# A change to a kernel

A Trainium2 kernel in Tile. Each change is traced through the code before it is run; then its result is given, and at the end why.

## The reference

~~~python
import math
import jax, jax.numpy as jnp
from jax import lax
import numpy as np
D_MODEL = 1024
BATCH = 1
SEQ = 2048
DEPTH = 1
HG_HEADS = 4
HG_KDIM = 128
HG_VDIM = 128
HG_WIDTH = HG_HEADS * HG_KDIM
CHUNK = 32
LRU_WIDTH = 512
LRU_BLOCKS = 8
LRU_BLOCK_DIM = LRU_WIDTH // LRU_BLOCKS
CONV_WIDTH = 4
LRU_C = 8.0
D_MIX = HG_WIDTH + LRU_WIDTH
D_IN = 4 * HG_WIDTH + 2 * LRU_WIDTH
D_FF = -(-8 * D_MODEL // (3 * 256)) * 256
EPS = 1e-6
kernel_name = 'hybrid_hgrn2_rglru_parallel_heads'
def rms_norm(x, w):
    xf = x.astype(jnp.float32)
    y = xf * lax.rsqrt(jnp.mean(xf * xf, axis=-1, keepdims=True) + EPS)
    return (y * w.astype(jnp.float32)).astype(x.dtype)
def hgrn2_mix(q, f_logit, i, g, lb, norm_w):
    B, S, _ = q.shape
    out_dtype = q.dtype
    qf = jax.nn.silu(q.astype(jnp.float32))
    f = lb + (1.0 - lb) * jax.nn.sigmoid(f_logit.astype(jnp.float32))
    log_f = jnp.log(f)
    k = 1.0 - f
    v = i.astype(jnp.float32)
    n_chunks = S // CHUNK
    def to_chunks(t, d):
        return t.reshape(B, n_chunks, CHUNK, HG_HEADS, d).transpose(1, 0, 3, 2, 4)
    qc, kc, gc, vc = to_chunks(qf, HG_KDIM), to_chunks(k, HG_KDIM), to_chunks(log_f, HG_KDIM), to_chunks(v, HG_VDIM)
    causal = jnp.tril(jnp.ones((CHUNK, CHUNK), dtype=bool))
    def step(state, xs):
        q_, k_, lg, v_ = xs
        b = jnp.cumsum(lg, axis=-2)
        b_last = b[..., -1:, :]
        q_dec = q_ * jnp.exp(b)
        k_dec = k_ * jnp.exp(-b)
        scores = jnp.where(causal, jnp.einsum('bhtk,bhsk->bhts', q_dec, k_dec), 0.0)
        o = jnp.einsum('bhts,bhsv->bhtv', scores, v_) + jnp.einsum('bhtk,bhkv->bhtv', q_dec, state)
        k_state = k_ * jnp.exp(b_last - b)
        new_state = jnp.exp(b_last)[..., 0, :, None] * state + jnp.einsum('bhsk,bhsv->bhkv', k_state, v_)
        return new_state, o
    state0 = jnp.zeros((B, HG_HEADS, HG_KDIM, HG_VDIM), jnp.float32)
    _, o = lax.scan(step, state0, (qc, kc, gc, vc))
    o = o.transpose(1, 0, 3, 2, 4).reshape(B, S, HG_HEADS, HG_VDIM)
    o = o * lax.rsqrt(jnp.mean(o * o, axis=-1, keepdims=True) + EPS) * norm_w.astype(jnp.float32)
    o = o * jax.nn.silu(g.astype(jnp.float32).reshape(B, S, HG_HEADS, HG_VDIM))
    return o.reshape(B, S, HG_WIDTH).astype(out_dtype)
def rglru_mix(xb, gate_b, conv_w, conv_b, wa, ba, wx, bx, a_param):
    B, S, W = xb.shape
    out_dtype = xb.dtype
    x_pad = jnp.pad(xb, ((0, 0), (CONV_WIDTH - 1, 0), (0, 0)))
    xc = conv_b + sum(x_pad[:, tap:tap + S] * conv_w[tap] for tap in range(CONV_WIDTH))
    xc = xc.astype(jnp.float32)
    xblk = xc.reshape(B, S, LRU_BLOCKS, LRU_BLOCK_DIM)
    r = jax.nn.sigmoid(jnp.einsum('bsnd,nde->bsne', xblk, wa.astype(jnp.float32)).reshape(B, S, W) + ba)
    ig = jax.nn.sigmoid(jnp.einsum('bsnd,nde->bsne', xblk, wx.astype(jnp.float32)).reshape(B, S, W) + bx)
    log_a = -LRU_C * r * jax.nn.softplus(-a_param.astype(jnp.float32))
    a = jnp.exp(log_a)
    b_in = jnp.sqrt(-jnp.expm1(2.0 * log_a)) * (ig * xc)
    def combine(lhs, rhs):
        a1, b1 = lhs
        a2, b2 = rhs
        return a1 * a2, a2 * b1 + b2
    _, h = lax.associative_scan(combine, (a, b_in), axis=1)
    y = h * jax.nn.gelu(gate_b.astype(jnp.float32), approximate=True)
    return y.astype(out_dtype)
def setup_inputs(seed: int = 0) -> dict:
    key = jax.random.key(seed)
    ks = jax.random.split(key, 20)
    f32 = jnp.float32
    nrm = lambda k, shape, scale: (jax.random.normal(k, shape, f32) * scale)
    s_lru = jax.random.uniform(ks[12], (DEPTH, LRU_WIDTH), f32, 0.9, 0.999) ** (1.0 / LRU_C)
    return {
        'x': nrm(ks[0], (BATCH, SEQ, D_MODEL), 1.0),
        'mix_norm_w': 1.0 + nrm(ks[1], (DEPTH, D_MODEL), 0.02),
        'w_in': nrm(ks[2], (DEPTH, D_MODEL, D_IN), D_MODEL ** -0.5),
        'hg_lb': nrm(ks[3], (DEPTH + 1, HG_WIDTH), 0.5),
        'hg_norm_w': 1.0 + nrm(ks[4], (DEPTH, HG_VDIM), 0.02),
        'conv_w': nrm(ks[5], (DEPTH, CONV_WIDTH, LRU_WIDTH), CONV_WIDTH ** -0.5),
        'conv_b': nrm(ks[6], (DEPTH, LRU_WIDTH), 0.02),
        'lru_wa': nrm(ks[7], (DEPTH, LRU_BLOCKS, LRU_BLOCK_DIM, LRU_BLOCK_DIM), LRU_BLOCK_DIM ** -0.5),
        'lru_ba': nrm(ks[8], (DEPTH, LRU_WIDTH), 0.02),
        'lru_wx': nrm(ks[9], (DEPTH, LRU_BLOCKS, LRU_BLOCK_DIM, LRU_BLOCK_DIM), LRU_BLOCK_DIM ** -0.5),
        'lru_bx': nrm(ks[10], (DEPTH, LRU_WIDTH), 0.02),
        'lru_a': jnp.log(s_lru) - jnp.log1p(-s_lru),
        'w_out': nrm(ks[11], (DEPTH, D_MIX, D_MODEL), D_MIX ** -0.5),
        'ffn_norm_w': 1.0 + nrm(ks[13], (DEPTH, D_MODEL), 0.02),
        'w_gate_up': nrm(ks[14], (DEPTH, D_MODEL, 2 * D_FF), D_MODEL ** -0.5),
        'w_down': nrm(ks[15], (DEPTH, D_FF, D_MODEL), D_FF ** -0.5),
        'final_norm_w': 1.0 + nrm(ks[16], (D_MODEL,), 0.02),
    }
def reference(x, mix_norm_w, w_in, hg_lb, hg_norm_w, conv_w, conv_b, lru_wa, lru_ba,
              lru_wx, lru_bx, lru_a, w_out, ffn_norm_w, w_gate_up, w_down, final_norm_w):
    lb_all = jnp.cumsum(jax.nn.softmax(hg_lb.astype(jnp.float32), axis=0), axis=0)
    h = x
    for l in range(DEPTH):
        xn = rms_norm(h, mix_norm_w[l])
        proj = jnp.einsum('bsd,de->bse', xn, w_in[l])
        q, f_logit, i_v, g, lru_x, lru_gate = jnp.split(
            proj, [HG_WIDTH, 2 * HG_WIDTH, 3 * HG_WIDTH, 4 * HG_WIDTH, 4 * HG_WIDTH + LRU_WIDTH], axis=-1)
        o_hg = hgrn2_mix(q, f_logit, i_v, g, lb_all[l], hg_norm_w[l])
        o_lru = rglru_mix(lru_x, lru_gate, conv_w[l], conv_b[l], lru_wa[l], lru_ba[l],
                          lru_wx[l], lru_bx[l], lru_a[l])
        mixed = jnp.concatenate([o_hg, o_lru], axis=-1)
        h = h + jnp.einsum('bse,ed->bsd', mixed, w_out[l])
        hn = rms_norm(h, ffn_norm_w[l])
        gate, up = jnp.split(jnp.einsum('bsd,df->bsf', hn, w_gate_up[l]), 2, axis=-1)
        h = h + jnp.einsum('bsf,fd->bsd', jax.nn.silu(gate) * up, w_down[l])
    return rms_norm(h, final_norm_w)
_drawn_inputs = setup_inputs
def setup_inputs(seed=0):
    import zlib
    import numpy as np
    out = dict(_drawn_inputs(seed))
    spreads = {}
    factors = {'mix_norm_w': 3.557,
     'hg_norm_w': 6.789,
     'lru_ba': 29.469,
     'lru_bx': 26.912,
     'ffn_norm_w': 11.897,
     'final_norm_w': 8.159,
     'conv_b': 3.298}
    for name, (base, spread) in spreads.items():
        noise = np.random.default_rng([zlib.crc32(name.encode()), seed]).standard_normal(out[name].shape)
        drawn = base * np.exp(spread * noise) if base else spread * noise
        out[name] = __import__('jax').numpy.asarray(drawn.astype(out[name].dtype))
    for name, factor in factors.items():
        out[name] = (out[name] * factor).astype(out[name].dtype)
    return out
~~~

## The kernel

This version passes the check below. Parts that the changes do not touch are left out, as marked.

~~~python
from contextlib import ExitStack
import concourse.bass as bass
import concourse.tile as tile
from concourse import mybir
from concourse._compat import with_exitstack
from concourse.masks import make_identity
F32 = mybir.dt.float32
F32R = mybir.dt.float32r
AF = mybir.ActivationFunctionType
ALU = mybir.AluOpType
P = 128
SEQ = 2048
D = 1024
# ... lines 14 to 16 left out
DFF = 2816
NF = DFF // P
EPS = 1e-6
T = 1024
CW = 512
NC = T // CW
TPC = CW // P
NTT = T // P
SUB = 32
NPAIR = NF // 2
# ... lines 27 to 29 left out
def hybrid_layer(ctx: ExitStack, tc: tile.TileContext, x, x_t, norm_w, cols, w_in, gate_w, w_out, w_gu, w_down, out):
    nc = tc.nc
    const = ctx.enter_context(tc.tile_pool(name="const", bufs=1))
    sb = ctx.enter_context(tc.tile_pool(name="sb", bufs=1))
    small = ctx.enter_context(tc.tile_pool(name="small", bufs=2))
    psp = ctx.enter_context(tc.tile_pool(name="ps", bufs=4, space=bass.MemoryType.PSUM))
    dram = ctx.enter_context(tc.tile_pool(name="dram", bufs=1, space=bass.MemoryType.DRAM))
    def f(t):
        return t.bitcast(F32)
    def page(nm, dt=F32):
        return sb.tile([P, CW], dt, tag="pg", name=nm, bufs=16)
    def xin(nm):
        return sb.tile([P, CW], F32, tag="xin", name=nm, bufs=4)
    def block(nm, dt=F32R):
        return sb.tile([P, 4, CW], dt, tag="bt", name=nm, bufs=14)
    def wslot(nm, shape=(P, D)):
        return sb.tile(list(shape), F32R, tag="w", name=nm, bufs=9)
    def rawt(nm, shape=(P, D)):
        return sb.tile(list(shape), F32, tag="raw", name=nm, bufs=3)
    def late(nm):
        return sb.tile([P, CW], F32, tag="late", name=nm, bufs=5)
    def bank(nm):
        return psp.tile([P, CW], F32, tag="mm", name=nm)
    def aux(nm):
        return psp.tile([P, CW], F32, tag="aux", name=nm)
# ... lines 55 to 89 left out
    def parameters():
# ... lines 91 to 107 left out
        v.tensor_scalar(out=omlb, in0=lb, scalar1=-1.0, scalar2=1.0, op0=ALU.mult, op1=ALU.add)
# ... lines 109 to 114 left out
        v.tensor_scalar(out=zr, in0=ze, scalar1=2.0, scalar2=None, op0=ALU.add)
# ... lines 116 to 119 left out
        for c in (13.0, 11.0, 9.0, 7.0, 5.0, 3.0):
            v.scalar_tensor_tensor(out=zp, in0=zp, scalar=1.0 / c, in1=zs2, op0=ALU.add, op1=ALU.mult)
        v.scalar_tensor_tensor(out=zp, in0=zp, scalar=1.0, in1=zs, op0=ALU.add, op1=ALU.mult)
        v.tensor_scalar(out=zr, in0=za, scalar1=-1.0, scalar2=0.0, op0=ALU.mult, op1=ALU.max)
        v.scalar_tensor_tensor(out=zr, in0=zp, scalar=2.0, in1=zr, op0=ALU.mult, op1=ALU.add)
        v.tensor_scalar(out=msp, in0=zr, scalar1=8.0, scalar2=None, op0=ALU.mult)
        v.tensor_scalar(out=nmsp, in0=zr, scalar1=-8.0, scalar2=None, op0=ALU.mult)
        return lb, omlb, nomlb, msp, nmsp, gwh, gwl
    class Stream:
        def __init__(self, specs):
            self.specs, self.made, self.next = specs, {}, 0
# ... lines 131 to 137 stand in the diff
            self.made[i] = (hi, lo)
        def take(self, n=1):
            res = []
            for i in range(self.next, self.next + n):
                if i not in self.made:
                    self.emit(i)
                res.append(self.made.pop(i))
            self.next += n
            return res
        def ahead(self, n):
# ... lines 148 to 151 left out
    for half in range(2):
        for s in range(24):
            specs.append((w_in[s], f"in{half}_{s}"))
        for c in range(NC):
            for s in range(8):
                specs.append((w_out[s], f"o{half}_{c}_{s}"))
    ws = Stream(specs)
    def wvec(i, nm):
        t = rawt(nm)
        nc.sync.dma_start(out=t, in_=norm_w[i].partition_broadcast(P))
        return t
# ... lines 163 to 171 left out
    def split(dst, src, scale=None):
        if scale is None:
            nc.scalar.copy(out=dst[0], in_=src)
            v.tensor_tensor(out=dst[1], in0=src, in1=f(dst[0]), op=ALU.subtract)
        else:
            nc.scalar.activation(out=dst[0], in_=src, func=AF.Copy, scale=scale)
            v.scalar_tensor_tensor(out=dst[1], in0=src, scalar=scale, in1=f(dst[0]), op0=ALU.mult, op1=ALU.subtract)
    def act_tile(nm):
        return [[block(f"{nm}_{s}{n}") for n in range(2)] for s in range(2)]
    def part(xt, s, k, ts=slice(0, CW)):
        return xt[s][k // 4][:, k % 4, ts]
    def transposed(tt, n, src, nm):
        ps = aux("tp_%s_%d" % (nm, n))
# ... lines 185 to 187 left out
    def transpose_in(dst, tt, n, src, nm, scale=None):
        split([dst[s][n][:, :, tt * P : (tt + 1) * P] for s in range(2)], transposed(tt, n, src, nm), scale)
    def feat_mm(w, xt, nm):
        ps = bank(nm)
        whi, wlo = w
        for k in range(KT):
            hi, lo = part(xt, 0, k), part(xt, 1, k)
# ... lines 195 to 199 left out
    def tok_mm(w4, xt, tt, nm):
        ps = bank(nm)
        tsl = slice(tt * P, (tt + 1) * P)
        for k in range(KT):
            whi, wlo = w4[k // 2]
            ks = slice((k % 2) * CW, (k % 2 + 1) * CW)
            hi, lo = part(xt, 0, k, tsl), part(xt, 1, k, tsl)
# ... lines 207 to 210 left out
    def hg_pre(h, psq, psf, nm):
# ... lines 212 to 236 left out
        G = small.tile([P, TPC, 4], F32, tag="G", name="G" + nm)
# ... lines 238 to 244 left out
        QI, W = page("QI" + nm), page("W" + nm)
        qv, ev, nv, iv, wv = q5(sq), q5(eb), q5(nx), q5(QI), q5(W)
# ... lines 247 to 269 left out
        W, Wy, K, KU, G = (st[k] for k in ("W", "Wy", "K", "KU", "G"))
# ... lines 271 to 363 left out
        for tt in range(TPC):
# ... lines 365 to 391 left out
    def norm_steps(half, c):
        o = half * T + c * CW
        box = {}
        def stat(tt):
            nm = f"x{half}_{c}_{tt}"
            if tt == 0:
                box["dg"], box["pbc"] = late(f"dg{half}_{c}"), aux(f"tpb{half}_{c}")
            dg, pbc = box["dg"], box["pbc"]
            rs = rstd_of(load_x(half, c, tt, nm), nm)
            ts = slice(tt * P, (tt + 1) * P)
            nc.gpsimd.tensor_scalar(out=dg[:, ts], in0=ident, scalar1=rs, scalar2=None, op0=ALU.mult)
            nc.tensor.matmul(pbc[:, ts], lhsT=ones.broadcast_to([P, P]), rhs=dg[:, ts], start=True, stop=True)
        def apply(k):
            if k == 0:
                box["xn"] = act_tile(f"xn{half}_{c}")
            p = xin(f"xk{half}_{c}_{k}")
            nc.sync.dma_start(out=p, in_=x_t[k * P : (k + 1) * P, o : o + CW])
            v.scalar_tensor_tensor(
                out=p, in0=p, scalar=par[:, C_NW + k : C_NW + k + 1], in1=box["pbc"], op0=ALU.mult, op1=ALU.mult
            )
            split([part(box["xn"], s, k) for s in range(2)], p)
        return box, [lambda tt=tt: stat(tt) for tt in range(TPC)], [lambda k=k: apply(k) for k in range(KT)]
    def tt_(out, a, b, op, e=None):
# ... lines 415 to 510 stand in the diff
            n = len(names)
            hi, lo = (wslot(f"wgu{'hl'[z]}{i}_{self.nm}", (P, 2, CW)) for z in range(2))
            split((hi[:, 0:n, :], lo[:, 0:n, :]), self.raw.pop(i)[:, 0:n, :])
            for u, name in enumerate(names):
                self.op[name] = hi[:, u, :], lo[:, u, :]
    def product(ps, w, b, first):
        for k in range(4):
            ks = slice(k * P, (k + 1) * P)
            hi, lo = b[0][:, k, :], b[1][:, k, :]
            for n, (s, x) in enumerate(((0, hi), (1, hi), (0, lo))):
                nc.tensor.matmul(
                    ps, lhsT=w[s][:, ks], rhs=x, start=first and k + n == 0, stop=k == 3 and n == 2, skip_group_check=not first
                )
    quads = [(half, j, m) for half in range(2) for j in range(NPAIR) for m in range(2)]
    made = {}
    def sums(q):
        if q < len(quads) and q not in made:
            half, j, m = quads[q]
            made[q] = Sums(q % NQ, f"{half}_{j}_{m}")
        return made.get(q)
    def sums_start(q):
        s = sums(q)
# ... lines 533 to 545 stand in the diff
            end = stop and half == 0
            for i, name in enumerate(ORDER):
                product(dst[name], s.op.pop(name), bops[name], name in ("p1", "p5", "p2"))
                if name == "p1":
                    e1 = page("e1" + nm)
                    nc.scalar.copy(out=e1, in_=ba)
                elif name == "p5":
                    e5 = page("e5" + nm)
                    nc.scalar.copy(out=e5, in_=bb)
                elif name == "p6":
                    e2 = page("e2" + nm)
                    nc.scalar.copy(out=e2, in_=ba)
                elif name == "p3":
                    tt_(e2, e2, bb, ADD)
# ... lines 560 to 562 left out
                    else:
                        tt_(e2, e2, sg12, MUL)
                        a21 = e2
                elif name == "p7":
                    tt_(e5, e5, ba, ADD)
# ... lines 568 to 570 left out
                    else:
                        v.scalar_tensor_tensor(out=e5, in0=e5, scalar=-1.0, in1=sg22, op0=MUL, op1=MUL)
                        a22 = e5
                elif name == "p2":
                    tt_(e1, e1, bc_, ADD)
# ... lines 576 to 578 left out
                    else:
                        tt_(e1, e1, sg11, MUL)
                        a11 = e1
                else:
                    if m == 0:
                        sg21 = page("sg21" + nm)
# ... lines 585 to 659 stand in the diff
            sums_f[half, g] = small.tile([P, 4], F32, tag="sf", name=f"sf{half}_{g}", bufs=8)
        ss = sums_f[half, g]
        junk = late(f"jf{half}_{g}_{n}")
# ... lines 663 to 669 stand in the diff
            rs = ss[:, 2:3]
            v.scalar_tensor_tensor(out=rs, in0=ss[:, 0:1], scalar=EPS, in1=ss[:, 1:2], op0=ADD, op1=ADD)
            nc.gpsimd.tensor_tensor(out=rs, in0=rs, in1=mhalf[:, 0:1], op=ALU.pow)
        else:
            rs = rstd_of(hp, f"f{half}_{g}")
        for n in range(2):
            nsl = slice(n * CW, (n + 1) * CW)
            v.scalar_tensor_tensor(out=hp[n], in0=hp[n], scalar=rs, in1=fin[g][:, nsl], op0=MUL, op1=MUL)
            nc.sync.dma_start(out=out[r0 : r0 + P, nsl], in_=hp[n])
    fin = {}
    DORDER = ("p1", "p2", "p6", "p5", "p3", "p7", "p4")
# ... lines 681 to 729 stand in the diff
                seq[s][0].fetch(seq[s][1])
        def make(s, part):
# ... lines 732 to 738 stand in the diff
        fetch(1)
        for tt in range(TPC):
            residual_load(half, hp, tt, 0)
        for s, (gr, i) in enumerate(seq):
            name, nm = DORDER[i], gr.nm
            end = gr is groups[-1]
            if name in ("p1", "p5"):
                ma = [bank(f"pda{name[1]}_{tt}_{nm}") for tt in range(TPC)]
            elif name in ("p6", "p7"):
                mb = [aux(f"pdb{name[1]}_{tt}_{nm}") for tt in range(TPC)]
            ps_ = mb if name in ("p6", "p7", "p4") else ma
            a, w = gr.a.pop(name), gr.w.pop(name)
            first = name in ("p1", "p6", "p5", "p7")
            for tt in range(TPC):
                tsl = slice(tt * P, (tt + 1) * P)
                ps = ps_[tt]
                for q in range(gr.n):
                    ahi, alo = (a[q // 2][z][:, q % 2, tsl] for z in range(2))
                    whi, wlo = (w[z][:, q, :] for z in range(2))
                    for n, (x, y) in enumerate(((ahi, whi), (ahi, wlo), (alo, whi))):
                        nc.tensor.matmul(
                            ps, lhsT=x, rhs=y, start=first and q + n == 0, stop=q == gr.n - 1 and n == 2, skip_group_check=not first
                        )
                h00, h01 = hp[tt]
                h10, h11 = hp[TPC + tt]
                if name == "p1":
                    if tt not in u2:
                        u2[tt] = late(f"u2_{tt}_{nm}")
                        nc.scalar.copy(out=u2[tt], in_=ps)
                    else:
# ... lines 769 to 809 stand in the diff
        if half == 0:
            xt = [norm_first()]
            ws.ahead(4)
            nb, stats, applies = norm_steps(0, 1)
            for f_ in stats:
                f_()
            later = []
            lb, omlb, nomlb, msp, nmsp, gwh, gwl = parameters()
        for c in range(NC):
            if c == 1 and half == 0:
                for f_ in applies:
                    f_()
                xt.append(nb["xn"])
            xn = xt[c]
            if c == 0:
                wv = ws.take(4)
                vts = []
            vt = block(f"v{half}_{c}", F32)
            vts.append(vt)
            for tt in range(TPC):
                ps = tok_mm(wv, xn, tt, f"pv{half}_{c}_{tt}")
                nc.scalar.copy(out=vt[:, tt, :], in_=ps)
                if later:
                    later.pop(0)()
        ys = [block(f"y{half}_{c}", F32) for c in range(NC)]
        pend = []
        def run_pending():
            for p in pend:
                p.pop(0)()
            pend[:] = [p for p in pend if p]
        for s in range(8):
            i = s // 2
            ws.ahead(2)
            wa, wb = ws.take(2)
            ws.ahead(2)
            for c in range(NC):
# ... lines 846 to 849 left out
                if s % 2 == 0:
                    st = hg_pre(i, pa, pb, nm)
                    nxt = [
                        lambda i=i, st=st, c=c, nm=nm: hg_mid(i, c, st, vts[c], nm),
                        lambda i=i, st=st, c=c, nm=nm: hg_post(i, st, vts[c], nm),
                    ]
                else:
# ... lines 857 to 865 stand in the diff
            for tt in range(TPC):
                ps = tok_mm(wg, xt[c], tt, f"pg{half}_{c}_{tt}")
                run_pending()
                sg = page(f"sg{half}_{c}_{tt}")
                nc.scalar.activation(out=sg, in_=ps, func=AF.Silu)
                v.tensor_tensor(out=vts[c][:, tt, :], in0=vts[c][:, tt, :], in1=sg, op=ALU.mult)
            mx = act_tile(f"mx{half}_{c}")
            for tt in range(TPC):
                transpose_in(mx, tt, 0, vts[c][:, tt, :], f"o{half}_{c}_{tt}", par[:, C_HN : C_HN + 1])
            for u in range(NU):
                split([part(mx, s, 4 + u) for s in range(2)], ys[c][:, u, :])
            mixes.append(mx)
        wffn = wvec(1, f"wffn{half}")
        if half == 0:
            boxes, steps = [], [[], []]
            for c in range(NC):
                nb, stats, applies = norm_steps(1, c)
# ... lines 883 to 889 stand in the diff
            for n in range(2):
                p = hp[g][n]
                v.scalar_tensor_tensor(out=p, in0=p, scalar=rs, in1=wffn[:, n * CW : (n + 1) * CW], op0=MUL, op1=MUL)
        def turn_h(half, g, hp):
            nm = f"hs{half}_{g}"
            for n in range(2):
                pt = transposed(g, n, hp[g][n], nm)
                q = late(f"ht{nm}_{n}")
                nc.scalar.copy(out=q.rearrange("p (k t) -> p k t", t=P), in_=pt)
                nc.sync.dma_start(
                    out=hn_d[half][n][:, :, g * P : (g + 1) * P].rearrange("k p t -> p k t"), in_=q.rearrange("p (k t) -> p k t", t=P)
                )
        later, turns = [], []
        for c in range(NC):
            todo = len(steps[c])
            for n in range(2):
                wo = ws.take(4)
                for tt in range(TPC):
                    g = c * TPC + tt
                    nm = f"h{half}_{g}_{n}"
                    xr = xin("xr" + nm)
                    nc.sync.dma_start(out=xr, in_=x[t0 + g * P : t0 + (g + 1) * P, n * CW : (n + 1) * CW])
                    ps = tok_mm(wo, mixes[c], tt, "po" + nm)
# ... lines 913 to 915 left out
                    if n == 1:
                        later.append(lambda half=half, g=g, wffn=wffn, hp=hp: scale_h(half, g, wffn, hp))
                        turns.append(lambda half=half, g=g, hp=hp: turn_h(half, g, hp))
                    if (n, c) != (1, 1):
                        if len(turns) > 2 or (n == 0 and turns):
                            turns.pop(0)()
                        if later:
                            later.pop(0)()
                    i = n * TPC + tt + 1
                    while steps[c] and todo - len(steps[c]) < -(-todo * i // 8):
                        steps[c].pop(0)()
                    if half == 1 and c == 1 and n == 1 and tt == 0:
                        sums_start(0)
                        sums(0).make(0)
                        sums(0).done.add(0)
        later = [lambda a=later, b=turns, i=i: ([a.pop(0)()] if a else 0, b.pop(0)() if i > 1 and b else 0) for i in range(7)]
        later = [f for a in later for f in ((lambda: None, a) if half else (a,))]
        if half == 0:
            xt = [b["xn"] for b in boxes]
        else:
            first = sums(0)
            for i in range(1, 3):
                first.make(i)
# ... lines 939 to 962 stand in the diff
    a = {k: np.asarray(t) for k, t in i.items()}
    W = 512
    def by_rows(w):
        n = w.shape[1] // W
        w = w.reshape(4, 2, P, n, W).transpose(3, 0, 2, 1, 4)
        return w.reshape(n * 4, P, D)
    def by_cols(w):
        n = w.shape[1] // P
        return w.reshape(KT, P, n, P).transpose(2, 1, 0, 3).reshape(n, P, D)
    def by_quads(w):
        t = by_cols(w).reshape(2, NPAIR, 2, P, 2, W)
        return t.transpose(2, 4, 1, 0, 3, 5).reshape(4, 2 * NPAIR, P, W)
    w = a["w_in"][0]
    q, f_, v_, g_, lx, lg = (w[:, j * W : (j + 1) * W] for j in range(6))
    units = [by_rows(v_)]
    for j in range(4):
        s = slice(j * P, (j + 1) * P)
        units += [by_cols(t[:, s]) for t in (q, f_, lx, lg)]
    units.append(by_rows(g_))
    def col(t):
        return t.reshape(-1, 4, P).transpose(2, 0, 1).reshape(P, -1)
    cols = [col(t) for t in (a["hg_lb"], a["conv_w"][0], a["conv_b"], a["lru_ba"], a["lru_bx"], a["lru_a"])]
    cols = np.concatenate(cols + [a["mix_norm_w"][0].reshape(KT, P).T, a["hg_norm_w"][0][:, None]], axis=1)
    gate_w = np.zeros((P, 2, NU, P), np.float32)
    for m, t in enumerate((a["lru_wa"][0], a["lru_wx"][0])):
# ... lines 988 to 990 left out
    return {
        "x": a["x"][0],
        "x_t": a["x"][0].T,
        "norm_w": np.stack([a["mix_norm_w"][0], a["ffn_norm_w"][0], a["final_norm_w"]]),
        "cols": cols,
        "w_in": np.concatenate(units, axis=0),
# ... lines 997 to 1003 stand in the diff
    import concourse.bacc as bacc
    from concourse.bass_utils import run_bass_kernel_spmd
    laid = _layout(inputs)
    nc = bacc.Bacc("TRN2", target_bir_lowering=False, num_devices=1, dynamic_dma_scratch_size=1024)
    arrays, args = {}, []
    for name in _INS:
        t = np.ascontiguousarray(laid[name])
        arrays["in_" + name] = t
        args.append(nc.dram_tensor("in_" + name, t.shape, mybir.dt.from_np(t.dtype), kind="ExternalInput").ap())
    o = nc.dram_tensor("out_h", (SEQ, D), mybir.dt.float32, kind="ExternalOutput").ap()
# ... lines 1014 to 1016 left out
    return r.results[0]["out_h"].reshape(1, SEQ, D)
~~~

## The check

Each version is built for the chip and then run in the instruction-level simulator with its race detector on. The run must end, and the outputs must be finite and agree with the reference within bounds. A version can fail by a data race, a semaphore race, a deadlock, NaN or inf, wrong values, a read of memory that it has not written, or a refusal by the build. The simulator fills memory that was never written with NaN and refuses most reads of bytes that still belong to an earlier tile. Tile gives a tile its slot at its first write; tiles of one tag take their slots in the order in which the code first writes them, while other ready work may be reordered; a deadlock over slots is found when the kernel is built. The race detector takes semaphore waits and drains, with what follows from them, as order. Queue order serves between TensorE's matmuls and transposes, except in the row-tile case below; on another engine it does not order a compute instruction's write after an earlier compute instruction's read, whatever the distance. It also counts as data races, when nothing orders them, two engines on one PSUM bank and 32-partition quadrant, reads included; two matmuls from different row tiles of one tiling mode into one bank and quadrant; and two Pool instructions in which different Q7 cores both read or both write the same 16 partitions, the cores being counted from each operand's start partition. A wait on an engine's compute instruction covers its earlier compute instructions. Most reads of SBUF or PSUM bytes last written under another tensor's name are refused, padding included.

## Change 1, to the kernel above

~~~diff
--- before.py
+++ after.py
@@ -131,7 +131,7 @@
         def emit(self, i):
             src, nm = self.specs[i]
             raw = rawt("raw_" + nm)
-            nc.sync.dma_start(out=raw, in_=src)
+            self.last = nc.sync.dma_start(out=raw, in_=src)
             hi, lo = wslot("whi_" + nm), wslot("wlo_" + nm)
             nc.scalar.copy(out=hi, in_=raw)
             v.tensor_tensor(out=lo, in0=raw, in1=f(hi), op=ALU.subtract)
@@ -415,96 +415,101 @@
         (e or v).tensor_tensor(out=out, in0=a, in1=b, op=op)
     LET = dict(p1="a", p2="b", p3="c", p4="d", p5="e", p6="f", p7="g")
     ADD, SUB_, MUL = ALU.add, ALU.subtract, ALU.mult
-    def acts(src, nm, direct):
-        ops = {}
-        held = []
+    def acts(src, nm):
+        ops, held, pages = {}, [], {}
         def put(name, k, p, scale=None):
+            if name not in ops:
+                ops[name] = [block(f"act_{LET[name]}{s}_{nm}") for s in range(2)]
             split([ops[name][s][:, k, :] for s in range(2)], p, scale)
-        pages = {}
-        def open_(names):
-            for name in names:
-                ops[name] = [block(f"act_{LET[name]}{s}_{nm}") for s in range(2)]
+        def get(k, n, c, t, mk):
+            p = mk(f"{t}{k}_{nm}")
+            nc.sync.dma_start(out=p, in_=src[n][k, :, c * CW : (c + 1) * CW])
+            return p
         def early(k):
-            if k == 0:
-                open_(("p1", "p5"))
-            b11, b12 = (xin(f"{t}{k}_{nm}") for t in ("b11e_", "b12e_"))
-            for p, c in ((b11, 0), (b12, 1)):
-                nc.sync.dma_start(out=p, in_=src[0][k, :, c * CW : (c + 1) * CW])
+            b11, b12 = get(k, 0, 0, "b11e_", xin), get(k, 0, 1, "b12e_", xin)
             put("p1", k, b11)
             tt_(b12, b11, b12, SUB_)
             put("p5", k, b12)
         def load(k):
-            if k == 0:
-                open_(("p1", "p5", "p6", "p3", "p7", "p2", "p4") if direct else ("p6", "p3", "p7"))
-            b11, b12 = (xin(f"{t}{k}_{nm}") for t in ("b11_", "b12_"))
-            b21, b22 = ((late if direct else page)(f"{t}{k}_{nm}") for t in ("b21_", "b22_"))
-            for p, n, c in ((b11, 0, 0), (b12, 0, 1), (b22, 1, 1), (b21, 1, 0)):
-                nc.sync.dma_start(out=p, in_=src[n][k, :, c * CW : (c + 1) * CW])
-            pages[k] = b11, b12, b21, b22
+            pages[k] = [get(k, n, c, t, mk) for n, c, t, mk in ((0, 0, "b11_", xin), (0, 1, "b12_", xin), (1, 1, "b22_", page), (1, 0, "b21_", page))]
         def one(k):
-            b11, b12, b21, b22 = pages[k]
-            if direct:
-                put("p1", k, b11)
+            b11, b12, b22, b21 = pages[k]
             tt_(b11, b11, b12, SUB_)
-            if direct:
-                put("p5", k, b11)
         def two(k):
-            b11, b12, b21, b22 = pages[k]
+            b11, b12, b22, b21 = pages[k]
             tt_(b11, b11, b22, ADD)
             put("p6", k, b11, -1.0)
             tt_(b12, b22, b12, SUB_)
             put("p3", k, b22)
             put("p7", k, b12)
-            if direct:
-                put("p2", k, b21)
-                tt_(b21, b11, b21, SUB_)
-                put("p4", k, b21)
-                return
             tt_(b22, b11, b21, SUB_)
             held.append((b21, b22))
         def rest(i):
-            name = ("p2", "p4")[i]
-            ops[name] = [block(f"act_{LET[name]}{s}_{nm}") for s in range(2)]
             for k in range(4):
-                put(name, k, held[k][i])
+                put(("p2", "p4")[i], k, held[k][i])
+        def mid(k):
+            b11, b12, b22 = get(k, 0, 0, "b11m_", xin), get(k, 0, 1, "b12m_", xin), get(k, 1, 1, "b22m_", xin)
+            tt_(b11, b11, b12, SUB_)
+            tt_(b11, b11, b22, ADD)
+            put("p6", k, b11, -1.0)
+            put("p3", k, b22)
+        def third(k):
+            b12, b22 = get(k, 0, 1, "b12t_", xin), get(k, 1, 1, "b22t_", xin)
+            tt_(b12, b22, b12, SUB_)
+            put("p7", k, b12)
+        def fourth(k):
+            put("p2", k, get(k, 1, 0, "b21f_", xin))
+        def fifth(k):
+            b11, b12, b22, b21 = (get(k, n, c, t, xin if n == 0 else late) for n, c, t in ((0, 0, "b11v_"), (0, 1, "b12v_"), (1, 1, "b22v_"), (1, 0, "b21v_")))
+            tt_(b11, b11, b12, SUB_)
+            tt_(b22, b22, b21, SUB_)
+            tt_(b11, b11, b22, ADD)
+            put("p4", k, b11)
+        def four(f_):
+            return [lambda k=k: f_(k) for k in range(4)]
         steps = [lambda: load(0)]
         for k in range(4):
             steps.append(lambda k=k: (one(k), load(k + 1) if k < 3 else None))
             steps.append(lambda k=k: two(k))
-        if direct:
-            return ops, steps, []
-        return ops, [[lambda k=k: early(k) for k in range(4)], steps], [lambda: rest(0), lambda: rest(1)]
+        return ops, [four(early), steps], [lambda: rest(0), lambda: rest(1)], [four(f_) for f_ in (early, mid, third, fourth, fifth)]
     ORDER = ("p1", "p5", "p6", "p3", "p7", "p2", "p4")
     PIECE = 2
     NQ = 2 * NPAIR
-    gu_s = [[dram.tile([PIECE, P, CW], F32, name=f"gus{i}_{p}") for p in range(NQ // PIECE)] for i in range(4)]
-    def combine(p, step):
-        qs = slice(p * PIECE, (p + 1) * PIECE)
-        a11, a12, a21, a22 = (w_gu[i, qs] for i in range(4))
-        s1, s2, s3, s4 = (gu_s[i][p] for i in range(4))
+    def sum_tiles(n, nm):
+        return [
+            [dram.tile([min(PIECE, n - p), P, CW], F32, name=f"{nm}{i}_{p}") for p in range(0, n, PIECE)] for i in range(4)
+        ]
+    gu_s, dn_s = sum_tiles(NQ, "gus"), sum_tiles(NPAIR, "dns")
+    def combine(w, sums_, p, step):
+        s1, s2, s3, s4 = (sums_[i][p] for i in range(4))
+        n = s1.shape[0]
+        a11, a12, a21, a22 = (w[i, p * PIECE : p * PIECE + n] for i in range(4))
         if step == 0:
-            for s, a in ((s1, a21), (s3, a11), (s2, a11), (s4, a12)):
-                nc.sync.dma_start(out=s, in_=a)
+            with tc.issue_after(ws.last.ins):
+                for s, a in ((s1, a21), (s3, a11), (s2, a11), (s4, a12)):
+                    nc.sync.dma_start(out=s, in_=a)
         else:
             for s, a in (((s1, a22), (s3, a21)), ((s2, s1),), ((s4, s2),))[step - 1]:
                 nc.gpsimd.dma_start(out=s, in_=a, accum_op=ADD, max_dma_last_dim=8192)
-    combines = [
-        [lambda p=t - k, k=k: combine(p, k) for k in range(4) if 0 <= t - k < NQ // PIECE] for t in range(NQ // PIECE + 3)
-    ]
+    pieces = [(w_gu, gu_s, p) for p in range(NQ // PIECE)] + [(w_down, dn_s, p) for p in range(len(dn_s[0]))]
+    def combines(t):
+        for step in range(4):
+            i = t - 2 * step
+            if i >= 0 and i % 2 == 0 and i // 2 < len(pieces):
+                combine(*pieces[i // 2], step)
+    def summed(w, sums_, name, j, n):
+        i = {"p1": 0, "p2": 1, "p4": 3}.get(name)
+        if i is not None:
+            return w[i, j : j + n]
+        return sums_[{"p5": 0, "p6": 1, "p7": 2, "p3": 3}[name]][j // PIECE][j % PIECE : j % PIECE + n]
     class Sums:
         def __init__(self, q, nm):
             self.q, self.nm, self.op, self.raw, self.done = q, nm, {}, {}, set()
-        def source(self, name):
-            q = self.q
-            i = {"p1": 0, "p2": 1, "p4": 3}.get(name)
-            if i is not None:
-                return w_gu[i, q]
-            return gu_s[{"p5": 0, "p6": 1, "p7": 2, "p3": 3}[name]][q // PIECE][q % PIECE]
         def load(self, i):
             names = ORDER[2 * i : 2 * i + 2]
             r = rawt(f"raw{i}_{self.nm}", (P, 2, CW))
             for u, name in enumerate(names):
-                nc.sync.dma_start(out=r[:, u, :], in_=self.source(name))
+                nc.sync.dma_start(out=r[:, u, :], in_=summed(w_gu, gu_s, name, self.q, 1)[0])
             self.raw[i] = r
         def make(self, i):
             names = ORDER[2 * i : 2 * i + 2]
@@ -533,13 +538,14 @@
         for i in range(3):
             s.load(i)
     def ffn_up(half, bops, between=()):
-        between = list(between)
+        between, chores = list(between), []
         q0 = half * NQ
         for q in range(q0, q0 + NQ):
             _, j, m = quads[q]
             nm = f"{half}_{j}_{m}"
             s, nxt = sums(q), sums(q + 1)
             mk = bank if m == 0 else aux
+            run, chores = chores, []
             ba, bb, bc_ = (mk(f"quad_{i}_{nm}") for i in "abc")
             dst = dict(p1=ba, p5=bb, p6=ba, p3=bb, p7=ba, p2=bc_, p4=ba)
             stop = q == q0 + NQ - 1
@@ -585,75 +591,48 @@
                         nc.scalar.activation(out=sg21, in_=ba, func=AF.Silu, scale=-1.0)
                     else:
                         v.scalar_tensor_tensor(out=sg21, in0=ba, scalar=-1.0, in1=sg21, op0=MUL, op1=MUL)
-                        store(half, j, a11, sg21, a21, a22)
+                        chores = store(half, j, a11, a21, sg21, a22)
                 ahead(s, nxt, i, end)
+                if run:
+                    run.pop(0)()
                 if between:
                     between.pop(0)()
             made.pop(q)
+        for f_ in chores:
+            f_()
     def ahead(s, nxt, i, end):
-        for t, k in ((s, {0: 1, 2: 2, 3: 3}.get(i)), (None if end else nxt, {5: 0}.get(i))):
+        for t, k in ((s, {0: 1, 1: 2, 3: 3}.get(i)), (None if end else nxt, {4: 0}.get(i))):
             if t is not None and k is not None and k not in t.done:
                 t.make(k)
                 t.done.add(k)
         for t, k in ((s, {0: 3}.get(i)), (None if end else nxt, {2: 0, 4: 1, 6: 2}.get(i))):
             if t is not None and k is not None and k not in t.raw and k not in t.done:
                 t.load(k)
-    def store(half, j, a11, a12, a21, a22):
-        if (half, j) in PLAIN:
-            for u, c, p in ((0, 0, a11), (1, 0, a12), (0, 1, a21), (1, 1, a22)):
-                nc.sync.dma_start(out=a_d[half][2 * j + u][c], in_=p)
-            return
-        s1, s2, s3, s4 = (xin(f"as{i}_{half}_{j}") for i in range(4))
-        tt_(s1, a21, a22, ADD)
-        tt_(s2, s1, a11, SUB_)
-        tt_(s3, a11, a21, SUB_)
-        tt_(s4, a12, s2, SUB_)
-        for name, p in (("p1", a11), ("p2", a12), ("p4", a22), ("p5", s1), ("p6", s2), ("p7", s3), ("p3", s4)):
-            nc.sync.dma_start(out=ao_d[half][name][j], in_=p)
+    def store(half, j, b11, b12, b21, b22):
+        t1, u, t3, t4 = (xin(f"as{i}_{half}_{j}") for i in range(4))
+        def sums_of():
+            tt_(t1, b11, b12, SUB_)
+            tt_(u, t1, b22, ADD)
+            tt_(t3, b22, b12, SUB_)
+            tt_(t4, u, b21, SUB_)
+        ops = (("p1", b11), ("p2", b21), ("p3", b22), ("p5", t1), ("p6", u), ("p7", t3), ("p4", t4))
+        if j < SPLIT:
+            sums_of()
+            for name, p in ops:
+                nc.sync.dma_start(out=ao_d[half][name][j], in_=p)
+            return []
+        def keep_(name, p):
+            hl = [sb.tile([P, CW], F32R, tag="late", name=f"ah{z}_{name}_{half}_{j}", bufs=5) for z in range(2)]
+            split(hl, p, -1.0 if name == "p6" else None)
+            for z in range(2):
+                nc.sync.dma_start(out=as_d[half][name][z][j - SPLIT], in_=f(hl[z]))
+        todo = [lambda name=name, p=p: keep_(name, p) for name, p in ops]
+        return [lambda: (sums_of(), todo[0]())] + todo[1:]
     def residual(half):
         hp = [[page(f"hd{half}_{g}_{n}") for n in range(2)] for g in range(NTT)]
         return hp
     def residual_load(half, hp, g, n):
         nc.sync.dma_start(out=hp[g][n], in_=h_d[half][g][n])
-    def down_plain(half, c, fs, hp, extra, ahead=()):
-        banks = [[(bank if n == 0 else aux)(f"pd{half}_{c}_{tt}_{n}") for n in range(2)] for tt in range(TPC)]
-        ops = {}
-        def ready(i):
-            if i >= len(fs) or i in ops:
-                return
-            f = fs[i]
-            nm = f"d{half}_{c}_{f}"
-            p = xin("a" + nm)
-            nc.sync.dma_start(out=p, in_=a_d[half][f][c])
-            a = wslot("a" + nm, (P, 2, CW))
-            split([a[:, s, :] for s in range(2)], p)
-            raw = rawt("raw_" + nm)
-            nc.sync.dma_start(out=raw, in_=w_down[f])
-            hi, lo = wslot("whi_" + nm), wslot("wlo_" + nm)
-            split((hi, lo), raw)
-            ops[i] = (a, hi, lo)
-        ready(0)
-        for i in range(len(fs)):
-            ready(i + 1)
-            ready(i + 2)
-            a, whi, wlo = ops.pop(i)
-            for tt in range(TPC):
-                tsl = slice(tt * P, (tt + 1) * P)
-                for n in range(2):
-                    ps, nsl = banks[tt][n], slice(n * CW, (n + 1) * CW)
-                    nc.tensor.matmul(ps, lhsT=a[:, 0, tsl], rhs=whi[:, nsl], start=(i == 0), stop=False)
-                    nc.tensor.matmul(ps, lhsT=a[:, 0, tsl], rhs=wlo[:, nsl], start=False, stop=False)
-                    nc.tensor.matmul(ps, lhsT=a[:, 1, tsl], rhs=whi[:, nsl], start=False, stop=(i == len(fs) - 1))
-                    if i == len(fs) - 1:
-                        tt_(hp[c * TPC + tt][n], hp[c * TPC + tt][n], ps, ADD)
-                if i == len(fs) - 1 and tt < len(ahead):
-                    ahead[tt]()
-            if extra:
-                extra.pop(0)()
-        for f_ in ahead[TPC:]:
-            f_()
-        for tt in range(TPC):
-            finish(half, c * TPC + tt, hp[c * TPC + tt])
     sums_f = {}
     def square(half, g, n, p):
         if (half, g) not in sums_f:
@@ -663,7 +642,11 @@
         nc.scalar.activation(out=junk, in_=p, func=AF.Square, scale=1.0 / 32.0, accum_out=ss[:, n : n + 1])
     def finish(half, g, hp):
         if g not in fin:
-            fin[g] = wvec(2, f"wfin{half}_{g}") if g % TPC == 0 else fin[g - 1]
+            if g % TPC == 0:
+                fin[g] = sb.tile([P, D], F32, tag="w", name=f"wfin{half}_{g}", bufs=9)
+                nc.sync.dma_start(out=fin[g], in_=norm_w[2].partition_broadcast(P))
+            else:
+                fin[g] = fin[g - 1]
         r0 = half * T + g * P
         if (half, g) in sums_f:
             ss = sums_f[half, g]
@@ -681,49 +664,42 @@
     class Group:
         def __init__(self, half, j0, n):
             self.half, self.j0, self.n, self.nm = half, j0, n, f"{half}_{j0}"
-            self.a, self.w, self.b, self.raws, self.t2 = {}, {}, None, {}, None
-        def load(self):
-            wv = w_down[2 * self.j0 : 2 * (self.j0 + self.n)].rearrange("(g u) p (n w) -> u n p g w", u=2, n=2)
-            self.b = {}
-            for u, n in ((0, 0), (1, 0), (0, 1), (1, 1)):
-                t = block(f"wd{'ab'[u]}{'xy'[n]}_{self.nm}", F32)
-                nc.sync.dma_start(out=t[:, 0 : self.n, :], in_=wv[u, n])
-                self.b[u, n] = t
+            self.a, self.w, self.raws, self.wraw = {}, {}, {}, {}
+            self.split = j0 >= SPLIT
+        def parts(self):
+            return [(k, min(2, self.n - k)) for k in range(0, self.n, 2)]
         def fetch(self, i):
             name = DORDER[i]
+            t = block(f"wr_{LET[name]}_{self.nm}", F32)
+            for k, m in self.parts():
+                nc.sync.dma_start(out=t[:, k : k + m, :], in_=summed(w_down, dn_s, name, self.j0 + k, m).rearrange("g p t -> p g t"))
+            self.wraw[i] = t
+            if self.split:
+                return
             rs = []
-            for k in range(0, self.n, 2):
-                m = min(2, self.n - k)
+            for k, m in self.parts():
                 r = rawt(f"ra_{LET[name]}{k}_{self.nm}", (P, 2, CW))
                 j = self.j0 + k
                 nc.sync.dma_start(out=r[:, 0:m, :], in_=ao_d[self.half][name][j : j + m].rearrange("g p t -> p g t"))
                 rs.append(r)
             self.raws[i] = rs
         def make(self, i, part):
-            name, n, b = DORDER[i], self.n, self.b
+            name, n = DORDER[i], self.n
             if part == 0:
                 self.w[name] = [block(f"wd_{LET[name]}{s}_{self.nm}") for s in range(2)]
                 self.a[name] = [[wslot(f"aop_{LET[name]}{s}{k}_{self.nm}", (P, 2, CW)) for s in range(2)] for k in range(0, n, 2)]
-                if name == "p6":
-                    self.t2 = block(f"wdt_{self.nm}", F32)
-                    tt_(self.t2[:, 0:n, :], b[1, 1][:, 0:n, :], b[0, 0][:, 0:n, :], SUB_)
-            k = 2 * (part % 2)
-            m = min(n, k + 2)
+                if self.split:
+                    for (k, m), t in zip(self.parts(), self.a[name]):
+                        j = self.j0 - SPLIT + k
+                        for z in range(2):
+                            nc.sync.dma_start(out=f(t[z])[:, 0:m, :], in_=as_d[self.half][name][z][j : j + m].rearrange("g p t -> p g t"))
+            k, m = self.parts()[part % 2]
             if part < 2:
-                x = {"p1": b[0, 0], "p2": b[1, 0], "p5": b[0, 0], "p3": b[1, 1], "p7": b[0, 1], "p4": b[1, 0]}.get(name, self.t2)
-                split([self.w[name][s][:, k:m, :] for s in range(2)], x[:, k:m, :])
-            else:
-                split([t[:, 0 : m - k, :] for t in self.a[name][k // 2]], self.raws[i][k // 2][:, 0 : m - k, :])
-            if part == 1:
-                d, x, y = {
-                    "p1": (b[0, 0], b[0, 1], b[0, 0]),
-                    "p6": (b[0, 1], b[1, 1], b[0, 1]),
-                    "p5": (b[1, 0], b[1, 0], self.t2),
-                }.get(name, (None, None, None))
-                if d is not None:
-                    tt_(d[:, 0:n, :], x[:, 0:n, :], y[:, 0:n, :], SUB_)
-    def down_quads(half, groups, hp, last):
-        groups = [Group(half, j0, n) for j0, n in groups]
+                split([self.w[name][s][:, k : k + m, :] for s in range(2)], self.wraw[i][:, k : k + m, :])
+            elif not self.split:
+                split([t[:, 0:m, :] for t in self.a[name][k // 2]], self.raws[i][k // 2][:, 0:m, :], -1.0 if name == "p6" else None)
+    def down_quads(half, hp, extra, after):
+        groups = [Group(half, j0, n) for j0, n in ((0, 4), (4, 4), (8, 3))]
         seq = [(g, i) for g in groups for i in range(7)]
         def fetch(s):
             if s < len(seq):
@@ -732,7 +708,6 @@
             if s < len(seq):
                 seq[s][0].make(seq[s][1], part)
         u2 = {}
-        groups[0].load()
         fetch(0)
         for q in range(4):
             make(0, q)
@@ -769,41 +744,46 @@
                         tt_(u2[tt], u2[tt], ps, ADD)
                 elif name == "p2":
                     tt_(h00, h00, ps, ADD)
-                    if end and last:
+                    if end:
                         square(half, tt, 0, h00)
                 elif name == "p6":
                     tt_(u2[tt], u2[tt], ps, ADD)
                     if end:
-                        for p in (h01, h10, h11):
-                            tt_(p, p, u2[tt], ADD)
+                        for p, op in ((h10, ADD), (h01, SUB_), (h11, SUB_)):
+                            tt_(p, p, u2[tt], op)
                 elif name == "p5":
-                    tt_(h11, h11, ps, ADD)
+                    tt_(h11, h11, ps, SUB_)
                 elif name == "p3":
-                    tt_(h01, h01, ps, ADD)
-                    if end and last:
+                    tt_(h10, h10, ps, ADD)
+                    if end:
+                        square(half, TPC + tt, 0, h10)
+                elif name == "p7":
+                    tt_(h11, h11, ps, SUB_)
+                    if end:
+                        square(half, TPC + tt, 1, h11)
+                        finish(half, TPC + tt, hp[TPC + tt])
+                else:
+                    tt_(h01, h01, ps, SUB_)
+                    if end:
                         square(half, tt, 1, h01)
-                        finish(half, tt, hp[tt])
-                elif name == "p7":
-                    tt_(h11, h11, ps, ADD)
-                    if end and last:
-                        square(half, TPC + tt, 1, h11)
-                else:
-                    tt_(h10, h10, ps, ADD)
-                    if end and last:
-                        square(half, TPC + tt, 0, h10)
-                        finish(half, TPC + tt, hp[TPC + tt])
+                        after.append(lambda tt=tt: finish(half, tt, hp[tt]))
+                        if half == 1:
+                            after.pop()()
                 make(s + 1, tt)
                 if tt == 1:
                     fetch(s + 2)
                 if s < 3:
                     residual_load(half, hp, *((tt, 1), (TPC + tt, 1), (TPC + tt, 0))[s])
-            if name == "p5" and not end:
-                groups[groups.index(gr) + 1].load()
+                for f_ in extra.pop((s, tt), ()):
+                    f_()
     h_d = [[[dram.tile([P, CW], F32, name=f"h{i}_{g}_{n}") for n in range(2)] for g in range(NTT)] for i in range(2)]
     hn_d = [[dram.tile([4, P, T], F32, name=f"hn{i}_{n}") for n in range(2)] for i in range(2)]
-    PLAIN = [(0, j) for j in range(8, NPAIR)]
-    a_d = {0: {2 * j + u: [dram.tile([P, CW], F32, name=f"a{2 * j + u}_{c}") for c in range(2)] for _, j in PLAIN for u in range(2)}}
-    ao_d = [{name: dram.tile([NPAIR, P, CW], F32, name=f"ao{i}_{name}") for name in ORDER} for i in range(2)]
+    SPLIT = 8
+    ao_d = [{name: dram.tile([SPLIT, P, CW], F32, name=f"ao{i}_{name}") for name in ORDER} for i in range(2)]
+    as_d = [
+        {name: [dram.tile([NPAIR - SPLIT, P, CW], F32, name=f"as{i}{z}_{name}") for z in range(2)] for name in ORDER}
+        for i in range(2)
+    ]
     bops = {}
     for half in range(2):
         t0 = half * T
@@ -857,9 +837,7 @@
                     r = lru_pre(i, pa, pb, nm)
                     nxt = [lambda i=i, r=r, c=c, nm=nm: lru_post(i, *r, ys[c], nm)]
                 pend.append(nxt)
-                if half == 0 and combines:
-                    for f_ in combines.pop(0):
-                        f_()
+                combines(half * 16 + s * NC + c)
         wg = ws.take(4)
         mixes = []
         for c in range(NC):
@@ -883,7 +861,7 @@
                 boxes.append(nb)
                 steps[c] = stats + applies
         else:
-            bops[0], steps, last = acts(hn_d[0], "0", False)
+            bops[0], steps, last, _ = acts(hn_d[0], "0")
         hp = {}
         def scale_h(half, g, wffn, hp):
             rs = rstd_of(hp[g], f"hs{half}_{g}")
@@ -939,24 +917,26 @@
                 first.done.add(i)
                 last.pop(0)()
     for half in range(2):
-        ffn_up(half, bops[half], later if half == 0 else ())
-        hp = residual(half)
+        ffn_up(half, bops[half], later)
+        hp, later = residual(half), []
+        extra = {}
         if half == 0:
-            down_quads(0, ((0, 4), (4, 4)), hp, False)
-            bops[1], steps, last = acts(hn_d[1], "1", True)
-            extra = steps + last
-            q = 2 * NPAIR
+            bops[1], _, _, (early, mid, third, fourth, fifth) = acts(hn_d[1], "1")
+            for k in range(4):
+                extra[4, k] = [early[k]]
+                extra[8 + k, 2] = [mid[k]]
+            q = NQ
             def first(i):
-                if i == 0:
-                    sums_start(q)
-                else:
-                    sums(q).make(i - 1)
-                    sums(q).done.add(i - 1)
-            for c in range(NC):
-                down_plain(0, c, range(16, NF), hp, extra, [lambda i=i: first(i) for i in range(4)] if c == 1 else ())
+                sums(q).make(i)
+                sums(q).done.add(i)
+            extra[20, 0] = [lambda: sums_start(q), third[0], third[1]]
+            extra[20, 1] = [third[2], third[3]]
+            extra[20, 2] = [lambda: first(0), fourth[0], fourth[1]]
+            extra[20, 3] = [fourth[2], fourth[3]]
+        down_quads(half, hp, extra, later)
+        if half == 0:
+            later = fifth + later
             fin.clear()
-        else:
-            down_quads(1, ((0, 4), (4, 4), (8, 3)), hp, True)
 _INS = ["x", "x_t", "norm_w", "cols", "w_in", "gate_w", "w_out", "w_gu", "w_down"]
 def _layout(i):
     import numpy as np
@@ -997,7 +977,7 @@
         "gate_w": gate_w.reshape(P, D),
         "w_out": by_rows(a["w_out"][0]),
         "w_gu": by_quads(a["w_gate_up"][0]),
-        "w_down": a["w_down"][0].reshape(NF, P, D),
+        "w_down": a["w_down"][0].reshape(NPAIR, 2, P, 2, W).transpose(3, 1, 0, 2, 4).reshape(4, NPAIR, P, W),
     }
 def kernel(**inputs):
     import numpy as np
~~~

### Trace

1. The hunks in order.
   - `Stream.emit` keeps its load as `self.last`.
   - `acts` loses `direct`. It gains lists `early`, `mid`, `third`, `fourth`, `fifth` that load from `hn_d` through `xin` and `late` (tags xin, late, bt).
   - `sum_tiles` makes DRAM tiles `gu_s` (11 pieces) and the new `dn_s`. `combine` takes the weight and the sums. The popped list `combines` becomes a function `combines(t)` over `pieces`. `summed` chooses the source of an operand.
   - `ffn_up` runs `chores` beside the quads. `ahead` moves two `make` calls.
   - `store` uses SPLIT=8: `ao_d` for j<8, `as_d` (high/low) for j in 8..10. `down_plain` is removed.
   - `finish` moves its weight from tag raw to tag w.
   - `Group` reads `w_down`/`dn_s` into `wr_*` blocks (tag bt) instead of combining on VectorE. `down_quads` has new signs, an `extra` dict and an `after` list.
   - The call in the s loop becomes `combines(half * 16 + s * NC + c)`.
   - The main FFN loop changes, and the `w_down` layout becomes (4, 11, 128, 512).

2. `self.last = nc.sync.dma_start(...)`, then `with tc.issue_after(ws.last.ins):`. Is `last` set by the first combine? Before it, `ws.ahead(4)` and `wv = ws.take(4)` run and `ahead` calls `emit`. It is set.

3. Shapes of the sums. `dram.tile([min(PIECE, n - p), P, CW])` with n=22 gives 11 pieces of 2. With n=NPAIR=11, p runs 0,2,4,6,8,10: five pieces of 2 and one of 1. In `combine`, `n = s1.shape[0]`, so `w[i, 10:11]` matches the last one. There is no out-of-bounds access here.

4. Algebra of the down product. The layout's `transpose(3, 1, 0, 2, 4)` gives index 2n+u, so a11, a12, a21, a22 are (n0,u0), (n0,u1), (n1,u0), (n1,u1).
   - Weight sums: s1=a21+a22 (p5), s2=a11+s1 (p6), s3=a11+a21 (p7), s4=a12+s2 (p3).
   - Activation sums: t1=b11-b12, u=t1+b22, t3=b22-b12, t4=u-b21, with p6 scaled by -1.
   - With A11 and A12 negated in the Winograd form, the outputs are h00=p1+p2, h10=u2+p5+p3, h11=-(u2+p7+p5) and h01=-(u2+p7+p4), where u2=p1+p6.
   - p3 accumulates on p5's bank, since `first` excludes p3 and `ma` is reused; p4 likewise accumulates on p7's. `tt_(h10, h10, ps, ADD)` therefore carries p5+p3, and `tt_(h01, h01, ps, SUB_)` carries p7+p4.

   The signs hold.

5. In-order accumulation of one set of sums: step 0 copies s1=a21, s3=a11, s2=a11, s4=a12. Step 1 adds a22 to s1 and a21 to s3. Step 2 adds s1 to s2, and step 3 adds s2 to s4. The adds run on `nc.gpsimd`. The Trainium skill's DMA page ties accumulate during DMA to the GpSimd queue, so the engine is legal. Every sum needs all its own steps before it is read.

6. Who schedules those steps? `pieces` holds 11 entries for `w_gu` (indices 0..10) and `len(dn_s[0])`=6 for `w_down` (indices 11..16), 17 in all. In `combines`, `i = t - 2 * step`, and the body runs only when i is even and `i // 2 < len(pieces)`. Piece k therefore gets step z at t=2k+2z.
   - Piece 0: t=0, 2, 4, 6.
   - Piece 10, the last of `w_gu`: t=20, 22, 24, 26.
   - Piece 11 (`dn_s[..][0]`): t=22, 24, 26, 28.
   - Piece 12: t=24, 26, 28, 30.
   - Piece 13: t=26, 28, 30, 32.
   - Piece 16: t=32, 34, 36, 38.

7. How far does t go? The call is `combines(half * 16 + s * NC + c)` with half in 0..1, s in 0..7, c in 0..1 and NC=T//CW=2. The first t is 0, a middle one is 16 (half 1, s 0, c 0), and the last is 16+14+1=31. Odd t does nothing, because i keeps t's parity. The last useful t is 30.
   - t=30 runs step 0 of piece 15, step 1 of piece 14, step 2 of piece 13 and step 3 of piece 12.
   - Piece 16 gets no step at all.
   - Pieces 13, 14 and 15 stop after steps 2, 1 and 0.

8. Could something drain the rest later? The old form was a list popped only at this site, and every line that used it is in the diff. The new main loop calls `ffn_up`, `residual`, `acts` and `down_quads`, and none of them calls `combines` or `combine`. An unchanged left-out line cannot call the new function form, since `combines` was a list there. The tail never runs.

9. Are the missing tiles read? `down_quads` builds groups (0,4), (4,4), (8,3) for each half. For the third, `parts()` gives (0,2) and (2,1). `fetch` then reads `summed(w_down, dn_s, name, 10, 1)`, which for p5, p6, p7 and p3 is `dn_s[0..3][5][0:1]`. The only writes to `dn_s` tiles are in `combine`, and piece 16 never enters it. So `wr_*` loads DRAM tiles that nothing has written, on every schedule. Pieces 13 to 15 (j=4..9) are written but incomplete: s4 of j=4,5 lacks s2, and later ones lack more. Those would give wrong values even without piece 16.

10. Remaining places. In `Group.make`, `part` 0..3 with `part % 2` indexes `parts()`, which has two entries for n=4 and for n=3, so it stays in range. `as_d` is written by `keep_` in chores: j=8 and 9 run beside later quads, and j=10 in the trailing `for f_ in chores`, before `down_quads` reads `as_d`. `ao_d` holds j<8, and groups 0 and 1 read only 0..7. The up path's `gu_s` finishes at t=26, before `ffn_up` of either half. `square` covers both columns of each `ss` before `finish`. `fin.clear()` runs before the stored `finish` lambdas, but g=0 comes first in `after`, so `fin[g - 1]` exists for the next ones.

11. Which failure comes first? The partial sums of pieces 13 to 15 are finite and would show only when outputs are compared. The read of `dn_s[..][5]` is met earlier, either when the kernel is built, because that tile has no write, or when the load executes in half 0's third group. If that load were let through, its NaN fill would reach `split`. The forecast is a failure by a read of never-written memory, with NaN as the nearest alternative.

Verdict before the run: it reads memory that it has not written, or goes out of bounds (chance of passing: 3 in 100).

### Result

The version produced NaN or inf.

~~~text
NonfiniteError: dns1_10_155 has 65536 nan elements, 100%
~~~

## Trying a fix

Steps 6, 7 and 9 found this. `dns1_10` is `dn_s[1][5]`, the s2 sum that `p6` reads first; its 65536 NaN elements are the whole 1 x 128 x 512 tile. The repair must supply t=32 to 38, completing pieces 13 to 16, before `down_quads`.

~~~diff
--- before.py
+++ after.py
@@ -845,4 +845,6 @@
                 ps = tok_mm(wg, xt[c], tt, f"pg{half}_{c}_{tt}")
                 run_pending()
+                if half == 1:
+                    combines(32 + c * TPC + tt)
                 sg = page(f"sg{half}_{c}_{tt}")
                 nc.scalar.activation(out=sg, in_=ps, func=AF.Silu)
~~~

With NC=2 and TPC=4 the added calls cover t=32 to 39, so piece 16 gets its four steps at 32, 34, 36 and 38, and pieces 13 to 15 finish on the way. Each step still follows the one before it in program order, and no SBUF or PSUM tile is added. The remaining risk is a value or ordering fault that the NaN hid in the third down group or in the stored operands; the recounted signs and indices agree. Chance of passing: 86 in 100.

The patched version passed the check.

The run confirms that the four added trips of even t complete the sums and that no second fault which the check can see was hidden; the patched version was not run on a chip. The patch cures the fault: it supplies the missing stages and keeps the spacing `2 * step`. It gives up only the confinement of the combines to the s loop. Another place to mend could be the start formula in `combines`, packed so that the last step falls at t=31 or before.

## Why change 1 failed

A staged pipeline hung on a loop must reach its last item's last stage, in the loop's own trips or in a flush after them, before the reader runs; otherwise the reader finds sums that were never made. The rule is from the code, plus the check's NaN fill of unwritten memory. Before the change, `combines` was a list of 14 entries, popped at a site that half 0 reaches 16 times, so every entry ran, and the down sums were made on VectorE in `Group.make`. By the code a run on a chip would give wrong values (not run): it would multiply by whatever DRAM held and by partial sums.

The trace in hindsight. The cause was right; steps 6, 7 and 9 decided it and hold.

Step 11 and the verdict put the wrong form first. They forecast a read of never-written memory, met "either when the kernel is built" or when the load executes, with NaN as the nearest alternative. The result settles it: the version was built, and the tile was reported as NaN, not refused as an unwritten read.

Step 8 inferred that no left-out line calls `combines`; the wholly NaN tile agrees with that. The incomplete pieces 13 to 15, named in steps 7 and 9, are completed in the patched version by t=36.

To carry over. When a change stretches staged work over the trips of an existing loop, compute the trip at which the last item's last stage falls and compare it with the loop's largest counter; what lies beyond must be run elsewhere before the reader.
